# A change to a kernel

A Trainium2 kernel in Tile for eight cores. Each change is traced through the code before it is run; then its result is given, and at the end why.

## The inputs

From the reference program:

~~~python
D_MODEL = 2048
BATCH = 1
SEQ = 256
DEPTH = 2
N_MIXERS = 2
N_CONV_LAYERS = (DEPTH + 1) // 2
N_GLA_LAYERS = DEPTH // 2
CONV_WIDTH = 31
GLA_HEADS = 4
GLA_DK = D_MODEL // 2
GLA_DV = D_MODEL
GLA_HEAD_K = GLA_DK // GLA_HEADS
GLA_HEAD_V = GLA_DV // GLA_HEADS
GLA_GATE_RANK = 16
GLA_GATE_TAU = 16.0
GLA_CHUNK = 64
GLA_IN_WIDTH = 2 * GLA_DK + 2 * GLA_DV + GLA_GATE_RANK
D_FF = -(-8 * D_MODEL // (3 * 256)) * 256
N_MOD = 6
EPS = 1e-6
kernel_name = "hybrid_conformerconv_gla_sandwich_adaln"
_drawn_inputs = setup_float32
def setup_float32(seed: int = 0) -> dict:
    key = jax.random.key(0)
    ks = iter(jax.random.split(key, 32))
    D = D_MODEL
    def nrm(shape, scale):
        return jax.random.normal(next(ks), shape, jnp.float32) * scale
    def gain(shape):
        return 1.0 + nrm(shape, 0.02)
    return {
        "x": nrm((BATCH, SEQ, D), 1.0),
        "c": nrm((BATCH, D), 1.0),
        "w_ada": nrm((DEPTH, D, N_MOD * D), D ** -0.5),
        "b_ada": nrm((DEPTH, N_MOD * D), 0.02),
        "pre_mix_g": gain((DEPTH, D)),
        "post_mix_g": gain((DEPTH, D)),
        "pre_ffn_g": gain((DEPTH, D)),
        "post_ffn_g": gain((DEPTH, D)),
        "conv_w_pw1": nrm((N_CONV_LAYERS, D, 2 * D), D ** -0.5),
        "conv_b_pw1": nrm((N_CONV_LAYERS, 2 * D), 0.02),
        "conv_w_dw": nrm((N_CONV_LAYERS, CONV_WIDTH, D), CONV_WIDTH ** -0.5),
        "conv_b_dw": nrm((N_CONV_LAYERS, D), 0.02),
        "conv_ln_g": gain((N_CONV_LAYERS, D)),
        "conv_ln_b": nrm((N_CONV_LAYERS, D), 0.02),
        "conv_w_pw2": nrm((N_CONV_LAYERS, D, D), D ** -0.5),
        "conv_b_pw2": nrm((N_CONV_LAYERS, D), 0.02),
        "gla_w_in": nrm((N_GLA_LAYERS, D, GLA_IN_WIDTH), D ** -0.5),
        "gla_w_gate_up": nrm((N_GLA_LAYERS, GLA_GATE_RANK, GLA_DK), GLA_GATE_RANK ** -0.5),
        "gla_b_gate": nrm((N_GLA_LAYERS, GLA_DK), 0.02),
        "gla_norm_g": gain((N_GLA_LAYERS, GLA_DV)),
        "gla_w_out": nrm((N_GLA_LAYERS, GLA_DV, D), GLA_DV ** -0.5),
        "ffn_w_in": nrm((DEPTH, D, 2 * D_FF), D ** -0.5),
        "ffn_w_out": nrm((DEPTH, D_FF, D), D_FF ** -0.5),
    }
def setup_float32(seed=0):
    import zlib
    import numpy as np
    out = dict(_drawn_inputs(seed))
    spreads = {}
    factors = {'post_mix_g': 3.116,
     'post_ffn_g': 3.977,
     'conv_b_pw1': 4.207,
     'conv_ln_g': 3.003,
     'gla_b_gate': 8.0,
     'gla_norm_g': 179.471,
     'conv_ln_b': 4.084,
     'conv_b_pw2': 2.7}
    for name, (base, spread) in spreads.items():
        noise = np.random.default_rng([zlib.crc32(name.encode()), seed]).standard_normal(out[name].shape)
        drawn = base * np.exp(spread * noise) if base else spread * noise
        out[name] = __import__('jax').numpy.asarray(drawn.astype(out[name].dtype))
    for name, factor in factors.items():
        out[name] = (out[name] * factor).astype(out[name].dtype)
    return out
def setup_inputs():
    return {k: jnp.asarray(v).astype(jnp.bfloat16) for k, v in setup_float32(0).items()}
~~~

## The kernel

This version passes the check below. Parts that the changes do not touch are left out, as marked.

~~~python
# ... lines 1 to 6 stand in the diff
AF = mybir.ActivationFunctionType
OP = mybir.AluOpType
P = 128
D = 2048
KT = 16
FF = 704
DFF = 5632
EPS = 1e-6
def input_shard_spec():
    r8 = ("core_a", "core_b", "hbm")
    return {
        "conv_w_pw2": (None, r8, None),
        "conv_w_dw": (None, None, r8),
# ... lines 20 to 28 left out
def kernel(tc, ins, outs):
    nc = tc.nc
    out = outs[0]
    pid = nc.partition_id()
    ctx = ExitStack()
    V, S, G, T, Q = nc.vector, nc.scalar, nc.gpsimd, nc.tensor, nc.sync
    def pool(name, bufs=1, psum=False):
        kw = dict(space=bass.MemoryType.PSUM) if psum else {}
        return ctx.enter_context(tc.tile_pool(name=name, bufs=bufs, **kw))
    with ctx:
        cp = pool("const")
        wp = pool("w16", 5)
        wp8 = pool("w8", 2)
        sp = pool("work", 2)
        pmm = pool("pmm", 4, psum=True)
        psm = pool("psm", 3, psum=True)
        ptr = pool("ptr", 1, psum=True)
        def ct(name, shape, dt=F32):
            return cp.tile(shape, dt, name=name)
        modr = [[ct(f"modr{l}{c}", [P, 8, 4]) for c in range(3)] for l in range(2)]
        rv = [[ct(f"rv{s}{h}", [P, 8, 256], BF) for h in range(2)] for s in range(2)]
        hT = [[ct(f"hT{s}{h}", [P, 8, 16, 16], BF) for h in range(2)] for s in range(2)]
        cst = [ct(f"cst{h}", [8, 256]) for h in range(2)]
        gst = [ct(f"gst{h}", [8, P]) for h in range(2)]
        shared = [t[:] for g in modr + rv + hT for t in g] + [t[:] for t in cst + gst]
# ... lines 54 to 64 stand in the diff
            if len(wd) >= 3:
                tc.add_manual_dep(
                    d.ins, wd[-3].ins.name,
                    mybir.DependencyInfo(mybir.DependencyClass.Sync, mybir.DependencyReason.DATA),
                    reason="pace")
            wd.append(d)
        def kload(t, parts):
            for i in range(4):
                ks = slice(i * 4, i * 4 + 4)
                for sl, src in parts:
                    wload(t[:, ks, sl], src.rearrange("(k p) m -> p k m", p=P)[:, ks, :])
# ... lines 76 to 123 stand in the diff
        V.memset(ones_c[:], 1.0 / D)
        ones_g = ct("ones_g", [P, 1])
# ... lines 126 to 170 stand in the diff
            xh = sp.tile(shape, F32, name=f"nx{shape[1]}")[:]
            t = sp.tile(shape, F32, name=f"nt{shape[1]}")[:]
            if scale != 1.0:
                V.tensor_scalar(xh, i, 0.5 * scale, 0.5 * EPS, op0=OP.mult, op1=OP.add)
            else:
                V.tensor_scalar(xh, i, EPS, 0.5, op0=OP.add, op1=OP.mult)
            V.tensor_scalar(t.bitcast(I32), xh.bitcast(I32), 1, None, op0=OP.logical_shift_right)
            V.tensor_scalar(o.bitcast(I32), t.bitcast(I32), -1.0, MAGIC, op0=OP.mult, op1=OP.add)
            for _ in range(2):
# ... lines 180 to 206 stand in the diff
            if flip[0]:
                S.copy(o, i)
            else:
                V.tensor_copy(o, i)
        modtok = {}
        M = {}
        def ada(l, c, w=None):
            if w is None:
                w = wp.tile([P, KT, 512], BF, name="w16")
                kload(w, [(slice(0, 512), ins["w_ada"][l, :, bass.ds(pid * 512 + c * 4096, 512)])])
            ps = psm.tile([P, 4], F32, name="ps")
            for m in range(4):
                for k in range(KT):
                    T.matmul(ps[:, m:m + 1], w[:, k, m * P:(m + 1) * P], cact[:, k:k + 1], start=(k == 0), stop=(k == KT - 1))
            s = ct(f"mods{l}{c}", [P, 4])
            V.tensor_copy(s[:], ps[:])
            modtok[l, c] = send(modr[l][c][:], s[:], repeat="R p f -> S p R f")
        def modv(l, c):
# ... lines 225 to 235 left out
            elif c == 1:
                a = ct(f"G1{l}", [P, 16])
                V.tensor_tensor(a[:], lo, g(1), OP.mult)
                M["G1", l], M["B2", l] = a[:], hi
            else:
                a = ct(f"A2{l}", [P, 16])
                V.scalar_tensor_tensor(a[:], lo, 1.0, g(2), op0=OP.add, op1=OP.mult)
                b = ct(f"G2{l}", [P, 16])
                V.tensor_tensor(b[:], hi, g(3), OP.mult)
                M["A2", l], M["G2", l] = a[:], b[:]
        def bank():
            return pmm.tile([P, 4, P], F32, name="mm")
        def outproj(h, s, lhs, ksizes, rhs, scale=None):
            sb = sp.tile([P, 8, KT, 16], BF, name="big")
            nk = len(ksizes)
            for b in range(4):
                ps = bank()
                for i in range(4):
# ... lines 254 to 259 stand in the diff
                    evac(o, i)
                else:
                    sc = scale.rearrange("p (s t) -> p s t", s=8)
                    for j in range(4):
                        V.tensor_tensor(sb[:, :, b * 4 + j, :], i[:, :, j, :], sc, OP.mult)
            return send(rv[s % 2][h][:], sb[:].rearrange("p s m t -> p s (m t)"), rearrange="R p S f -> S p R f")
        def stat(sq):
            st = psm.tile([P, 256], F32, name="ps")
            for m in range(KT):
                T.matmul(st[:, :16], ones[:], sq[:, m * 16:(m + 1) * 16], start=(m == 0), stop=(m == KT - 1))
            r = sp.tile([P, 16], F32, name="rstd")
            rsqrt(r[:], st[:, :16], [P, 16])
            return r
        B3 = [P, KT, 16]
        def bt(r):
            return r[:].unsqueeze(1).to_broadcast(B3)
        def bm(v):
# ... lines 277 to 285 stand in the diff
                T.matmul(y[:], ident[:], r[:, R, :], start=(R == 0), stop=(R == 7))
            ysrc = y[:].rearrange("p (m t) -> p m t", t=16)
            if s == 0:
                yb = sp.tile(B3, F32, name="yb")
                V.tensor_tensor(yb[:], ysrc, bm(pv[:, 14:30]), OP.add)
# ... lines 291 to 305 stand in the diff
                    for i in range(8):
                        T.transpose(pt[:16, i, :], xb[:, g * 8 + i, :], ident[:])
                    evac(fo[:, g * 1024:(g + 1) * 1024], pt[:16].rearrange("p m t -> p (m t)"))
                fin = rv[0][h]
                tok = send(fin[:].rearrange("p r f -> p (r f)"), fo[:], repeat="R p f -> S (R p) f")
# ... lines 311 to 323 stand in the diff
            htok[h, s] = send(dst[:].rearrange("p r m t -> p r (m t)"), hs[:].rearrange("p m t -> p (m t)"), repeat="R p f -> S p R f")
        h0 = [None, None]
        def mod0(h):
            t = h0[h] = hT[0][h][:].rearrange("p a b c -> p (a b c)").rearrange("p (m t) -> p m t", t=P)
            a, b = M["A1", 0], M["B1", 0]
# ... lines 329 to 355 stand in the diff
            for c in range(2):
# ... lines 357 to 365 stand in the diff
            V.tensor_copy(mean[:], st[:, 0:P])
            var = sp.tile([P, P], F32, name="var")
# ... lines 368 to 426 stand in the diff
            wqk = wp.tile([P, KT, 512], BF, name="w16")
            kload(wqk, [(slice(j * 256, (j + 1) * 256), wi[:, bass.ds(hq + j * 1024, 256)]) for j in range(2)])
            wvr = wp.tile([P, KT, 512], BF, name="w16")
            kload(wvr, [(slice(j * 256, (j + 1) * 256), wi[:, bass.ds(pid * 256 + 2048 + j * 2048, 256)]) for j in range(2)])
            wo = wp8.tile([P, 2, D], BF, name="w8")
            rload(wo, ins["gla_w_out"][0], 2)
            return wqk, wvr, wo
# ... lines 434 to 448 stand in the diff
            az = sp.tile([P, 2, P], F32, name="th")
            mz = sp.tile([P, 2, P], F32, name="mz")
            for d in range(2):
                zz = pz[:, d * P:(d + 1) * P]
                S.activation(az[:, d, :], zz, AF.Abs, bias=pv[:, 10 + d:11 + d])
                V.tensor_scalar(mz[:, d, :], zz, pv[:, 10 + d:11 + d], 0.0, op0=OP.add, op1=OP.min)
            S.activation(az[:], az[:], AF.Exp, scale=-1.0)
            S.activation(az[:], az[:], AF.Ln, bias=1.0)
# ... lines 457 to 529 stand in the diff
                            T.matmul(o, Sbf[:, d, e * P:(e + 1) * P], qi[:, 2 * d + ch, :], start=False, stop=(d == 1))
                if not (h == 1 and ch == 1):
                    pS = bank()
# ... lines 533 to 595 stand in the diff
~~~

## The check

Each version is built for the chip and then run in the instruction-level simulator with its race detector on. The run must end, and the outputs must be finite and agree with the reference within bounds. A version can fail by a data race, a semaphore race, a deadlock, NaN or inf, wrong values, a read of memory that it has not written, or a refusal by the build. The simulator fills memory that was never written with NaN and refuses most reads of bytes that still belong to an earlier tile. Tile gives a tile its slot at its first write; tiles of one tag take their slots in the order in which the code first writes them, while other ready work may be reordered; a deadlock over slots is found when the kernel is built. The race detector takes semaphore waits and drains, with what follows from them, as order. Queue order serves between TensorE's matmuls and transposes, except in the row-tile case below; on another engine it does not order a compute instruction's write after an earlier compute instruction's read, whatever the distance. It also counts as data races, when nothing orders them, two engines on one PSUM bank and 32-partition quadrant, reads included; two matmuls from different row tiles of one tiling mode into one bank and quadrant; and two Pool instructions in which different Q7 cores both read or both write the same 16 partitions, the cores being counted from each operand's start partition. A wait on an engine's compute instruction covers its earlier compute instructions. Most reads of SBUF or PSUM bytes last written under another tensor's name are refused, padding included.

## Change 1, to the kernel above

~~~diff
--- before.py
+++ after.py
@@ -1,6 +1,7 @@
 import numpy as np
 from contextlib import ExitStack
 import concourse.bass as bass
+from concourse.masks import make_identity
 from concourse import mybir
 BF = mybir.dt.bfloat16
 F32 = mybir.dt.float32
@@ -54,11 +55,35 @@
         NSEM = 6 + 8 + 6 + 2 + 2 + 2
         cc = ctx.enter_context(tc.collective(replica_groups=[list(range(8))], shared_outs=shared, sems=NSEM))
         sems = list(cc.sems)
+        ctx.enter_context(tc.manual_schedule())
+        S.preload_act_table_set("silu_and_others")
         def send(dst, src, **kw):
             sem = sems.pop(0)
             return sem, cc.remote_dma_broadcast_einops(dst, src, remote_sem=sem, **kw)
         def recv(tok, t):
             cc.wait_inc(tok[0], tok[1], acquire=[t[:]])
+        sides = []
+        def side(name, gen):
+            sides.append([name, gen, 0])
+            step(sides[-1])
+        def step(e):
+            n = next(e[1], None)
+            if n is None:
+                sides.remove(e)
+            else:
+                e[2] = n
+        def tick(n=1):
+            for e in list(sides):
+                e[2] -= n
+                if e[2] <= 0:
+                    step(e)
+        def finish(name):
+            for e in [x for x in sides if x[0] == name]:
+                while e in sides:
+                    step(e)
+        def idle():
+            while sides:
+                step(min(sides, key=lambda e: e[2]))
         wd = []
         def wload(o, i):
             d = Q.dma_start(out=o, in_=i)
@@ -76,48 +101,53 @@
         def rload(t, src, n):
             for i in range(n):
                 wload(t[:, i, :], src[i * P:(i + 1) * P, :])
-        q = S
         crow = ct("crow", [KT, P], BF)
-        q.dma_start(out=crow[:], in_=ins["c"][0].rearrange("(m p) -> m p", p=P))
-        ident_f = ct("ident_f", [P, P])
-        q.dma_start(out=ident_f[:], in_=nc.inline_tensor(np.eye(P, dtype=np.float32), name="idn")[:])
+        Q.dma_start(out=crow[:], in_=ins["c"][0].rearrange("(m p) -> m p", p=P))
         w_ada00 = wp.tile([P, KT, 512], BF, name="w16")
         kload(w_ada00, [(slice(0, 512), ins["w_ada"][0, :, bass.ds(pid * 512, 512)])])
-        xf = [sp.tile([P, D], BF, name="big") for _ in range(2)]
+        rowsE = ct("rowsE", [31, 256], BF)
+        S.dma_start(out=rowsE[:], in_=ins["conv_w_dw"][0])
+        xf = sp.tile([P, 2, D], BF, name="big")
         for h in range(2):
-            q.dma_start(out=xf[h][:], in_=ins["x"][0, h * P:(h + 1) * P, :])
+            S.dma_start(out=xf[:, h, :], in_=ins["x"][0, h * P:(h + 1) * P, :])
         rowsA = ct("rowsA", [P, P], BF)
+        rowsC = ct("rowsC", [96, 2, P], BF)
+        S.dma_start(out=rowsC[:], in_=ins["b_ada"].rearrange("l (m p) -> m l p", p=P))
         for i, n in enumerate(("pre_mix_g", "post_mix_g", "pre_ffn_g", "post_ffn_g")):
-            q.dma_start(out=rowsA[i * 32:(i + 1) * 32, :], in_=ins[n].rearrange("l (m p) -> (l m) p", p=P))
+            S.dma_start(out=rowsA[i * 32:(i + 1) * 32, :], in_=ins[n].rearrange("l (m p) -> (l m) p", p=P))
+        ident = ct("ident", [P, P], BF)
+        make_identity(nc, ident[:])
+        u = ct("u", [P, 2, 30 + 256], BF)
+        G.memset(u[:, :, 0:30], 0.0)
         rowsB = ct("rowsB", [30, P], BF)
         b1 = ins["conv_b_pw1"]
-        q.dma_start(out=rowsB[0:2, :], in_=b1[0, bass.ds(pid * 256, 256)].rearrange("(m p) -> m p", p=P))
-        q.dma_start(out=rowsB[2:4, :], in_=b1[0, bass.ds(pid * 256 + D, 256)].rearrange("(m p) -> m p", p=P))
+        G.dma_start(out=rowsB[0:2, :], in_=b1[0, bass.ds(pid * 256, 256)].rearrange("(m p) -> m p", p=P))
+        G.dma_start(out=rowsB[2:4, :], in_=b1[0, bass.ds(pid * 256 + D, 256)].rearrange("(m p) -> m p", p=P))
         for i, n in enumerate(("conv_b_dw", "conv_ln_g", "conv_ln_b", "gla_b_gate", "gla_norm_g")):
-            q.dma_start(out=rowsB[4 + 2 * i:6 + 2 * i, :], in_=ins[n][0].rearrange("(m p) -> m p", p=P))
-        q.dma_start(out=rowsB[14:30, :], in_=ins["conv_b_pw2"][0].rearrange("(m p) -> m p", p=P))
-        rowsC = [ct(f"rowsC{l}", [96, P], BF) for l in range(2)]
-        for l in range(2):
-            q.dma_start(out=rowsC[l][:], in_=ins["b_ada"][l].rearrange("(m p) -> m p", p=P))
-        rowsE = ct("rowsE", [31, 256], BF)
-        q.dma_start(out=rowsE[:], in_=ins["conv_w_dw"][0])
+            G.dma_start(out=rowsB[4 + 2 * i:6 + 2 * i, :], in_=ins[n][0].rearrange("(m p) -> m p", p=P))
+        G.dma_start(out=rowsB[14:30, :], in_=ins["conv_b_pw2"][0].rearrange("(m p) -> m p", p=P))
         xo = ct("xo", [32, D], BF)
         for h in range(2):
-            q.dma_start(out=xo[h * 16:(h + 1) * 16, :], in_=ins["x"][0, bass.ds(pid * 16 + h * P, 16), :])
+            G.dma_start(out=xo[h * 16:(h + 1) * 16, :], in_=ins["x"][0, bass.ds(pid * 16 + h * P, 16), :])
         wup = ct("wup", [16, 256], BF)
-        q.dma_start(out=wup[:], in_=ins["gla_w_gate_up"][0])
+        G.dma_start(out=wup[:], in_=ins["gla_w_gate_up"][0])
         pmask = np.array([[1.0 if a // 2 == b // 2 else 0.0 for b in range(8)] for a in range(8)], np.float32)
         mk = ct("mk", [8, 1])
-        q.dma_start(out=mk[:], in_=nc.inline_tensor(pmask, name="pairmask")[bass.ds(pid, 1), :].rearrange("o r -> r o"))
+        G.dma_start(out=mk[:], in_=nc.inline_tensor(pmask, name="pairmask")[bass.ds(pid, 1), :].rearrange("o r -> r o"))
         cm = np.zeros((P, 64), np.float32)
         for j in range(P):
             cm[j, (j % 64):] = 1.0
         cmask = ct("cmask", [P, 64])
-        q.dma_start(out=cmask[:], in_=nc.inline_tensor(cm, name="causal")[:])
+        G.dma_start(out=cmask[:], in_=nc.inline_tensor(cm, name="causal")[:])
         wa = ct("wa", [P, KT, 16], BF)
-        q.dma_start(out=wa[:], in_=ins["gla_w_in"][0, :, 6144:6160].rearrange("(k p) m -> p k m", p=P))
-        ident = ct("ident", [P, P], BF)
-        V.tensor_copy(ident[:], ident_f[:])
+        G.dma_start(out=wa[:], in_=ins["gla_w_in"][0, :, 6144:6160].rearrange("(k p) m -> p k m", p=P))
+        scmask = ct("scmask", [P, 256])
+        G.memset(scmask[:], 1.0)
+        for j in range(4):
+            G.memset(scmask[:, j * 64:j * 64 + 1], 0.0)
+        scm = [ct(f"scm{h}", [P, P], BF) for h in range(2)]
+        for h in range(2):
+            G.memset(scm[h][:], 0.0)
         ones = ct("ones", [P, P], BF)
         V.memset(ones[:], 1.0 / D)
         ones_c = ct("ones_c", [P, 1])
@@ -126,45 +156,6 @@
         V.memset(ones_g[:], 1.0 / 512)
         ones8 = ct("ones8", [8, P])
         V.memset(ones8[:], 1.0)
-        mask8 = ct("mask8", [8, P])
-        V.tensor_scalar(mask8[:], ones8[:], mk[:], None, op0=OP.mult)
-        scmask = ct("scmask", [P, 256])
-        G.memset(scmask[:], 1.0)
-        for j in range(4):
-            G.memset(scmask[:, j * 64:j * 64 + 1], 0.0)
-        scm = [ct(f"scm{h}", [P, P], BF) for h in range(2)]
-        for h in range(2):
-            G.memset(scm[h][:], 0.0)
-        u = ct("u", [P, 2, 30 + 256], BF)
-        G.memset(u[:, :, 0:30], 0.0)
-        def transp(dst, rows, n, eng=None):
-            pt = ptr.tile([P, 8, P], BF, name="pt")
-            T.transpose(pt[:, 0, :n], rows, ident[:n, :n])
-            (eng or V).tensor_copy(dst, pt[:, 0, :n])
-        pt = ptr.tile([P, 8, P], BF, name="pt")
-        T.transpose(pt[:, 0, :KT], crow[:], ident[:KT, :KT])
-        cth = sp.tile([P, KT], F32, name="cth")
-        S.activation(cth[:], pt[:, 0, :KT], AF.Tanh, scale=0.5)
-        c2 = sp.tile([P, KT], F32, name="c2")
-        V.tensor_scalar(c2[:], pt[:, 0, :KT], 0.5, None, op0=OP.mult)
-        cact = ct("cact", [P, KT], BF)
-        V.scalar_tensor_tensor(cact[:], cth[:], 1.0, c2[:], op0=OP.add, op1=OP.mult)
-        gv = ct("gv", [P, P])
-        transp(gv[:], rowsA[:], P)
-        pv = ct("pv", [P, 30])
-        transp(pv[:], rowsB[:], 30)
-        bada = [ct(f"bada{l}", [P, 96]) for l in range(2)]
-        for l in range(2):
-            transp(bada[l][:], rowsC[l][:], 96)
-        wdw = ct("wdw", [P, 2, 31])
-        for c in range(2):
-            transp(wdw[:, c, :], rowsE[:, c * P:(c + 1) * P], 31)
-        hbias = ct("hbias", [P, 30])
-        V.tensor_scalar(hbias[:], pv[:], 0.5, None, op0=OP.mult)
-        diag = wp.tile([P, 2, 31, P], BF, name="w16")
-        for c in range(2):
-            for t in range(31):
-                G.tensor_scalar(diag[:, c, t, :], ident[:], wdw[:, c, t:t + 1], None, op0=OP.mult)
         I32 = mybir.dt.int32
         MAGIC = float(0x5f3759df - (1 << 22))
         def rsqrt(o, i, shape, scale=1.0):
@@ -180,27 +171,60 @@
                 V.tensor_tensor(t, o, o, OP.mult)
                 V.tensor_tensor(t, t, xh, OP.mult)
                 V.scalar_tensor_tensor(o, t, 1.5, o, op0=OP.subtract, op1=OP.mult)
-        xown = ct("xown", [P, 2, KT, 16])
-        for g in range(4):
+        def transp(dst, rows, n, eng=None):
             pt = ptr.tile([P, 8, P], BF, name="pt")
-            for i in range(4):
-                m = g * 4 + i
-                T.transpose(pt[:, i, :32], xo[:, m * P:(m + 1) * P], ident[:32, :32])
-            V.tensor_copy(xown[:, :, g * 4:(g + 1) * 4, :], pt[:, 0:4, :32].rearrange("p m (h t) -> p h m t", h=2))
+            T.transpose(pt[:, 0, :n], rows, ident[:n, :n])
+            (eng or V).tensor_copy(dst, pt[:, 0, :n])
+        pt = ptr.tile([P, 8, P], BF, name="pt")
+        T.transpose(pt[:, 0, :KT], crow[:], ident[:KT, :KT])
+        cact = ct("cact", [P, KT], BF)
+        S.activation(cact[:], pt[:, 0, :KT], AF.Silu)
+        wdw = ct("wdw", [P, 2, 31])
+        for c in range(2):
+            transp(wdw[:, c, :], rowsE[:, c * P:(c + 1) * P], 31)
+        diag = wp.tile([P, 2, 31, P], BF, name="w16")
+        for c in range(2):
+            for t in range(31):
+                if (c * 31 + t) % 4 == 3:
+                    S.activation(diag[:, c, t, :], ident[:], AF.Copy, scale=wdw[:, c, t:t + 1])
+                else:
+                    V.tensor_scalar(diag[:, c, t, :], ident[:], wdw[:, c, t:t + 1], None, op0=OP.mult)
+                if c == 0 and t == 20:
+                    pass
         xhT = [hT[1][h][:].rearrange("p a b c -> p (a b c)").rearrange("p (m t) -> p m t", t=P) for h in range(2)]
+        rs = []
         for h in range(2):
             junk = rv[1][h][:].rearrange("p a b -> p (a b)")
             ss = sp.tile([P, 1], F32, name="ss")
-            S.activation(junk, xf[h][:], AF.Square, accum_out=ss[:])
-            rs = sp.tile([P, 1], F32, name="rs")
-            rsqrt(rs[:], ss[:], [P, 1], 1.0 / D)
-            V.tensor_scalar(xf[h][:], xf[h][:], rs[:], None, op0=OP.mult)
+            S.activation(junk, xf[:, h, :], AF.Square, accum_out=ss[:])
+            r = sp.tile([P, 1], F32, name="rs")
+            rsqrt(r[:], ss[:], [P, 1], 1.0 / D)
+            V.tensor_scalar(xf[:, h, :], xf[:, h, :], r[:], None, op0=OP.mult)
             for g in range(2):
                 pt = ptr.tile([P, 8, P], BF, name="pt")
                 for i in range(8):
                     m = g * 8 + i
-                    T.transpose(pt[:, i, :], xf[h][:, m * P:(m + 1) * P], ident[:])
+                    T.transpose(pt[:, i, :], xf[:, h, m * P:(m + 1) * P], ident[:])
                 S.copy(xhT[h][:, g * 8:(g + 1) * 8, :], pt[:])
+        bada = [ct(f"bada{l}", [P, 96]) for l in range(2)]
+        for l in range(2):
+            transp(bada[l][:], rowsC[:, l, :], 96)
+        gv = ct("gv", [P, P])
+        transp(gv[:], rowsA[:], P)
+        pv = ct("pv", [P, 30])
+        transp(pv[:], rowsB[:], 30)
+        hbias = ct("hbias", [P, 30])
+        V.tensor_scalar(hbias[:], pv[:], 0.5, None, op0=OP.mult)
+        xown = ct("xown", [P, 2, KT, 16])
+        mask8 = ct("mask8", [8, P])
+        def late_setup():
+            for g in range(4):
+                pt = ptr.tile([P, 8, P], BF, name="pt")
+                for i in range(4):
+                    m = g * 4 + i
+                    T.transpose(pt[:, i, :32], xo[:, m * P:(m + 1) * P], ident[:32, :32])
+                V.tensor_copy(xown[:, :, g * 4:(g + 1) * 4, :], pt[:, 0:4, :32].rearrange("p m (h t) -> p h m t", h=2))
+            V.tensor_scalar(mask8[:], ones8[:], mk[:], None, op0=OP.mult)
         flip = [0]
         def evac(o, i):
             flip[0] ^= 1
@@ -254,6 +278,7 @@
                     m = b * 4 + i
                     for k in range(nk):
                         T.matmul(ps[:, i, :], lhs(k, m), rhs(k), start=(k == 0), stop=(k == nk - 1))
+                    tick(nk / 16)
                 o = sb[:, :, b * 4:(b + 1) * 4, :]
                 i = ps[:].rearrange("p m (s t) -> p s m t", s=8)
                 if scale is None:
@@ -277,9 +302,10 @@
             return v.unsqueeze(2).to_broadcast(B3)
         rvtok = {}
         htok = {}
-        def bound(h, s):
+        def bound(h, s, gaps=(4, 2, 2)):
             l = s // 2
             r = rv[s % 2][h]
+            yield gaps[0]
             recv(rvtok[h, s], r)
             y = psm.tile([P, 256], F32, name="ps")
             for R in range(8):
@@ -291,15 +317,17 @@
                 ysrc = yb[:]
             sq = sp.tile([P, 256], BF, name="sq")
             S.activation(sq[:], ysrc.rearrange("p m t -> p (m t)"), AF.Square)
+            t1 = sp.tile(B3, F32, name="t1")
+            V.tensor_tensor(t1[:], ysrc, bm(M["G1" if s % 2 == 0 else "G2", l]), OP.mult)
+            yield gaps[1]
             r1 = stat(sq)
-            t1 = sp.tile(B3, F32, name="t1")
-            V.tensor_tensor(t1[:], ysrc, bt(r1), OP.mult)
-            V.tensor_tensor(t1[:], t1[:], bm(M["G1" if s % 2 == 0 else "G2", l]), OP.mult)
+            V.tensor_tensor(t1[:], t1[:], bt(r1), OP.mult)
             xo_ = xown[:, h]
             V.tensor_tensor(xo_, xo_, t1[:], OP.add)
             if s == 3:
                 xb = sp.tile([P, KT, 16], BF, name="xb")
                 V.tensor_copy(xb[:], xo_)
+                yield gaps[2]
                 fo = sp.tile([16, D], BF, name="big")
                 for g in range(2):
                     pt = ptr.tile([P, 8, P], BF, name="pt")
@@ -311,13 +339,14 @@
                 recv(tok, fin)
                 Q.dma_start(out=out[0, h * P:(h + 1) * P, :], in_=fin[:].rearrange("p r f -> p (r f)"))
                 return
+            a, b = (M["A2", l], M["B2", l]) if s % 2 == 0 else (M["A1", l + 1], M["B1", l + 1])
             sq2 = sp.tile([P, 256], BF, name="sq")
             S.activation(sq2[:], xo_.rearrange("p m t -> p (m t)"), AF.Square)
+            n1 = sp.tile(B3, F32, name="yb")
+            V.tensor_tensor(n1[:], xo_, bm(a), OP.mult)
+            yield gaps[2]
             r2 = stat(sq2)
-            a, b = (M["A2", l], M["B2", l]) if s % 2 == 0 else (M["A1", l + 1], M["B1", l + 1])
-            n1 = sp.tile(B3, F32, name="yb")
-            V.tensor_tensor(n1[:], xo_, bt(r2), OP.mult)
-            V.tensor_tensor(n1[:], n1[:], bm(a), OP.mult)
+            V.tensor_tensor(n1[:], n1[:], bt(r2), OP.mult)
             hs = sp.tile(B3, BF, name="hs")
             V.tensor_tensor(hs[:], n1[:], bm(b), OP.add)
             dst = hT[s % 2][h]
@@ -329,27 +358,33 @@
             for m in range(KT):
                 V.tensor_scalar(t[:, m, :], xhT[h][:, m, :], a[:, m:m + 1], b[:, m:m + 1], op0=OP.mult, op1=OP.add)
         cvb = {}
-        def conv1(h):
+        def pw1(h):
             t0 = h * P
             ps = bank()
-            for j in range(4):
+            for j in (2, 3, 0, 1):
                 for k in range(KT):
                     T.matmul(ps[:, j, :], w_pw1[:, k, j * P:(j + 1) * P], h0[h][:, k, :], start=(k == 0), stop=(k == KT - 1))
+                tick()
             th = sp.tile([P, 2, P], F32, name="th")
             ab = sp.tile([P, 2, P], F32, name="mz")
             for j in range(2):
                 S.activation(th[:, j, :], ps[:, 2 + j, :], AF.Tanh, scale=0.5, bias=hbias[:, 2 + j:3 + j])
                 V.tensor_scalar(ab[:, j, :], ps[:, j, :], pv[:, j:j + 1], 0.5, op0=OP.add, op1=OP.mult)
-            V.scalar_tensor_tensor(u[:, :, 30 + t0:30 + t0 + P], th[:], 1.0, ab[:], op0=OP.add, op1=OP.mult)
+                V.scalar_tensor_tensor(u[:, j, 30 + t0:30 + t0 + P], th[:, j, :], 1.0, ab[:, j, :], op0=OP.add, op1=OP.mult)
+        def dwconv(h):
+            t0 = h * P
             pc = bank()
+            vb = cvb[h] = sp.tile([P, 2, P], F32, name="c")
+            vq = cvb[h, "q"] = sp.tile([P, 2, P], F32, name="ei")
             for c in range(2):
                 for t in range(31):
                     T.matmul(pc[:, c, :], diag[:, c, t, :], u[:, c, t0 + t:t0 + t + P], start=(t == 0), stop=(t == 30))
-            vb = cvb[h] = sp.tile([P, 2, P], F32, name="c")
-            vq = sp.tile([P, 2, P], F32, name="ei")
-            for c in range(2):
+                tick(2)
                 S.activation(vb[:, c, :], pc[:, c, :], AF.Identity, bias=pv[:, 4 + c:5 + c])
-            V.tensor_tensor(vq[:], vb[:], vb[:], OP.mult)
+                S.activation(vq[:, c, :], pc[:, c, :], AF.Square, bias=pv[:, 4 + c:5 + c])
+        def convln(h, gaps=(1, 3, 99)):
+            vb, vq = cvb[h], cvb[h, "q"]
+            yield gaps[0]
             st = psm.tile([P, 256], F32, name="ps")
             for c in range(2):
                 T.matmul(st[:1, 0:P], ones_c[:], vb[:, c, :], start=(c == 0), stop=(c == 1))
@@ -357,9 +392,9 @@
                 T.matmul(st[:1, P:256], ones_c[:], vq[:, c, :], start=(c == 0), stop=(c == 1))
             sb = sp.tile([1, 256], F32, name="cstat")
             V.tensor_copy(sb[:], st[:1, :])
-            cvb[h, "t"] = send(cst[h][:], sb[:], repeat="R p f -> S (R p) f")
-        def conv2(h):
-            recv(cvb[h, "t"], cst[h])
+            tok = send(cst[h][:], sb[:], repeat="R p f -> S (R p) f")
+            yield gaps[1]
+            recv(tok, cst[h])
             st = psm.tile([P, 256], F32, name="ps")
             T.matmul(st[:], ones8[:], cst[h][:], start=True, stop=True)
             mean = sp.tile([P, P], F32, name="mean")
@@ -368,59 +403,63 @@
             V.tensor_tensor(var[:], mean[:], mean[:], OP.mult)
             V.tensor_tensor(var[:], st[:, P:256], var[:], OP.subtract)
             V.tensor_scalar(var[:], var[:], 0.0, None, op0=OP.max)
-            rv_ = sp.tile([P, P], F32, name="rvar")
-            rsqrt(rv_[:], var[:], [P, P])
-            var = rv_
+            rvar = sp.tile([P, P], F32, name="rvar")
+            rsqrt(rvar[:], var[:], [P, P])
             z = sp.tile([P, 2, P], F32, name="dq")
-            V.tensor_tensor(z[:], cvb[h][:], mean[:].unsqueeze(1).to_broadcast([P, 2, P]), OP.subtract)
-            V.tensor_tensor(z[:], z[:], var[:].unsqueeze(1).to_broadcast([P, 2, P]), OP.mult)
+            V.tensor_tensor(z[:], vb[:], mean[:].unsqueeze(1).to_broadcast([P, 2, P]), OP.subtract)
+            V.tensor_tensor(z[:], z[:], rvar[:].unsqueeze(1).to_broadcast([P, 2, P]), OP.mult)
+            sl = cvb[h, "s"] = sp.tile([P, 2, P], BF, name="sl")
             for c in range(2):
-                V.tensor_scalar(z[:, c, :], z[:, c, :], hbias[:, 6 + c:7 + c], hbias[:, 8 + c:9 + c], op0=OP.mult, op1=OP.add)
-            th = sp.tile([P, 2, P], F32, name="th")
-            S.activation(th[:], z[:], AF.Tanh)
-            sl = sp.tile([P, 2, P], BF, name="sl")
-            V.scalar_tensor_tensor(sl[:], th[:], 1.0, z[:], op0=OP.add, op1=OP.mult)
+                S.activation(sl[:, c, :], z[:, c, :], AF.Silu, scale=pv[:, 6 + c:7 + c], bias=pv[:, 8 + c:9 + c])
+        def pw2(h):
+            sl = cvb[h, "s"]
             rvtok[h, 0] = outproj(h, 0, lambda k, m: w_pw2[:, k, m * P:(m + 1) * P], [P, P], lambda k: sl[:, k, :])
-        def ffnw(l):
+        def ffnw_in(l, cs=(0, 1, 2)):
             wi = []
-            for c in range(3):
+            for c in cs:
                 n = 256 if c < 2 else 192
                 w = wp.tile([P, KT, 2 * n], BF, name="w16")
                 kload(w, [(slice(j * n, (j + 1) * n), ins["ffn_w_in"][l, :, bass.ds(pid * FF + c * 256 + j * DFF, n)]) for j in range(2)])
                 wi.append(w)
+            return wi
+        def ffnw_out(l):
             wo = wp.tile([P, 4, D], BF, name="w16")
             src = ins["ffn_w_out"][l]
             rload(wo, src, 4)
             wo2 = wp8.tile([P, 2, D], BF, name="w8")
-            wload(wo2[:, 0, :], src[4 * P:5 * P, :])
-            wload(wo2[0:64, 1, :], src[5 * P:FF, :])
-            return wi, wo, wo2
-        def ffn(h, l, W):
-            wi, wo, wo2 = W
+            wload(wo2[64:P, 0, :], src[512:576, :])
+            wload(wo2[0:64, 0, :], src[576:640, :])
+            wload(wo2[64:P, 1, :], src[640:704, :])
+            return wo, wo2
+        LO, HI = slice(0, 64), slice(64, P)
+        hids = {}
+        def ffn_in(h, l, c, w):
             s = 2 * l + 1
             hx = hT[(s - 1) % 2][h]
-            recv(htok[h, s - 1], hx)
-            hid = sp.tile([P, 6, P], BF, name="hid")
-            for c in range(3):
-                n = 256 if c < 2 else 192
-                ps = bank()
-                for j in range(2):
-                    for i in range(2):
-                        mlen = min(P, n - i * P)
-                        for k in range(KT):
-                            T.matmul(ps[:mlen, 2 * j + i, :], wi[c][:, k, j * n + i * P:j * n + i * P + mlen], hx[:, :, k, :],
-                                     start=(k == 0), stop=(k == KT - 1))
-                th = sp.tile([P, 2, P], F32, name="th")
-                grp = [(slice(0, P), slice(0, 2))] if c < 2 else [(slice(0, P), slice(0, 1)), (slice(0, 64), slice(1, 2))]
-                for pp, ii in grp:
-                    ui = slice(ii.start + 2, ii.stop + 2)
-                    S.activation(th[pp, ii, :], ps[pp, ii, :], AF.Tanh, scale=0.5)
-                    V.scalar_tensor_tensor(th[pp, ii, :], th[pp, ii, :], 1.0, ps[pp, ii, :], op0=OP.add, op1=OP.mult)
-                    V.scalar_tensor_tensor(hid[pp, 2 * c + ii.start:2 * c + ii.stop, :], th[pp, ii, :], 0.5, ps[pp, ui, :], op0=OP.mult, op1=OP.mult)
+            if c == 0:
+                recv(htok[h, s - 1], hx)
+                hids[h] = sp.tile([P, 6, P], BF, name="hid")
+            hid = hids[h]
+            ps = bank()
+            for j in range(4 if c < 2 else 3):
+                for k in range(KT):
+                    T.matmul(ps[:, j, :], w[:, k, j * P:(j + 1) * P], hx[:, :, k, :], start=(k == 0), stop=(k == KT - 1))
+                tick()
+            th = sp.tile([P, 2, P], F32, name="th")
+            if c < 2:
+                S.activation(th[:], ps[:, 0:2, :], AF.Silu)
+                V.tensor_tensor(hid[:, 2 * c:2 * c + 2, :], th[:], ps[:, 2:4, :], OP.mult)
+            else:
+                for (gp, gi), (up, ui), ko in (((LO, 0), (HI, 1), 4), ((HI, 0), (LO, 2), 4), ((LO, 1), (HI, 2), 5)):
+                    S.activation(th[up, ko - 4, :], ps[gp, gi, :], AF.Silu)
+                    V.tensor_tensor(hid[up, ko, :], th[up, ko - 4, :], ps[up, ui, :], OP.mult)
+        def ffn_out(h, l, W):
+            wo, wo2 = W
+            hid = hids[h]
             def lhs(k, m):
                 ms = slice(m * P, (m + 1) * P)
-                return wo[:, k, ms] if k < 4 else (wo2[:, 0, ms] if k == 4 else wo2[0:64, 1, ms])
-            rvtok[h, s] = outproj(h, s, lhs, [P] * 5 + [64], lambda k: hid[:, k, :] if k < 5 else hid[0:64, 5, :])
+                return wo[:, k, ms] if k < 4 else (wo2[:, 0, ms] if k == 4 else wo2[HI, 1, ms])
+            rvtok[h, 2 * l + 1] = outproj(h, 2 * l + 1, lhs, [P] * 5 + [64], lambda k: hid[:, k, :] if k < 5 else hid[HI, 5, :])
         def glaw():
             hq = (pid // 2) * 256
             wi = ins["gla_w_in"][0]
@@ -434,15 +473,23 @@
         Sst = ct("Sst", [P, 2, 256])
         Sbf = ct("Sbf", [P, 2, 256], BF)
         SC = 1.0 / 16
-        def gla(h, W):
+        def proj(ps, w, c0, hx):
+            for k in range(KT):
+                T.matmul(ps, w[:, k, c0:c0 + P], hx[:, :, k, :], start=(k == 0), stop=(k == KT - 1))
+            tick()
+        GL = {}
+        def gla_proj(h, W):
             wqk, wvr, wo = W
             hx = hT[1][h]
             recv(htok[h, 1], hx)
             pa = psm.tile([P, 256], F32, name="ps")
             for k in range(KT):
                 T.matmul(pa[:16, :P], wa[:, k, :], hx[:, :, k, :], start=(k == 0), stop=(k == KT - 1))
+            tick()
             aT = sp.tile([16, P], BF, name="aT")
             V.tensor_copy(aT[:], pa[:16, :P])
+            pq = bank()
+            proj(pq[:, 0, :], wqk, 0, hx)
             pz = psm.tile([P, 256], F32, name="ps")
             for d in range(2):
                 T.matmul(pz[:, d * P:(d + 1) * P], wup[:, d * P:(d + 1) * P], aT[:], start=True, stop=True)
@@ -457,73 +504,78 @@
             V.tensor_tensor(mz[:], mz[:], az[:], OP.subtract)
             c = sp.tile([P, 4, 64], F32, name="c")
             V.tensor_tensor_scan(c[:].rearrange("p a b -> p (a b)"), scmask[:], mz[:].rearrange("p a b -> p (a b)"), 0.0, op0=OP.mult, op1=OP.add)
-            pq = bank()
-            for j in range(4):
-                for k in range(KT):
-                    T.matmul(pq[:, j, :], wqk[:, k, j * P:(j + 1) * P], hx[:, :, k, :], start=(k == 0), stop=(k == KT - 1))
-            pvv = psm.tile([P, 256], F32, name="ps")
-            for j in range(2):
-                for k in range(KT):
-                    T.matmul(pvv[:, j * P:(j + 1) * P], wvr[:, k, j * P:(j + 1) * P], hx[:, :, k, :], start=(k == 0), stop=(k == KT - 1))
-            vf = sp.tile([P, 2, P], BF, name="vf")
-            S.copy(vf[:].rearrange("p a b -> p (a b)"), pvv[:])
-            ptv = ptr.tile([P, 8, P], BF, name="pt")
-            for j in range(2):
-                T.transpose(ptv[:, j, :], vf[:, j, :], ident[:])
-            vt = sp.tile([P, 256], BF, name="vt")
-            V.tensor_copy(vt[:], ptv[:, 0:2, :].rearrange("p a b -> p (a b)"))
-            pr = psm.tile([P, 256], F32, name="ps")
-            for j in range(2):
-                for k in range(KT):
-                    T.matmul(pr[:, j * P:(j + 1) * P], wvr[:, k, 256 + j * P:256 + (j + 1) * P], hx[:, :, k, :], start=(k == 0), stop=(k == KT - 1))
-            sr = sp.tile([P, 256], F32, name="sr")
-            S.activation(sr[:], pr[:], AF.Tanh, scale=0.5)
-            V.scalar_tensor_tensor(sr[:], sr[:], 1.0, pr[:], op0=OP.add, op1=OP.mult)
-            q4 = pq[:, 0:2, :].rearrange("p d (c t) -> p (d c) t", c=2)
-            k4 = pq[:, 2:4, :].rearrange("p d (c t) -> p (d c) t", c=2)
+            for j in range(1, 4):
+                proj(pq[:, j, :], wqk, j * P, hx)
             dq = sp.tile([P, 4, 2, 32], F32, name="dq")
             c2_ = c[:].rearrange("p a (i t) -> p a i t", i=2)
             for i in range(2):
                 V.tensor_tensor(dq[:, :, i, :], c2_[:, :, i, :], c[:, :, 32 * i + 15:32 * i + 16].to_broadcast([P, 4, 32]), OP.subtract)
             S.activation(dq[:], dq[:], AF.Exp, scale=SC)
-            qs = sp.tile([P, 4, 64], BF, name="qs")
-            V.scalar_tensor_tensor(qs[:], q4, SC, dq[:].rearrange("p a i t -> p a (i t)"), op0=OP.mult, op1=OP.mult)
             ei = sp.tile([P, 4, 64], F32, name="ei")
             S.activation(ei[:], c[:], AF.Exp, scale=SC)
-            qi = sp.tile([P, 4, 64], BF, name="sl")
-            V.scalar_tensor_tensor(qi[:], q4, SC, ei[:], op0=OP.mult, op1=OP.mult)
             dk = sp.tile([P, 4, 160], F32, name="dk")
             V.tensor_tensor(dk[:, :, 0:32], c[:, :, 0:32], c[:, :, 15:16].to_broadcast([P, 4, 32]), OP.subtract)
             V.tensor_tensor(dk[:, :, 32:96], c[:], c[:, :, 47:48].to_broadcast([P, 4, 64]), OP.subtract)
             V.tensor_tensor(dk[:, :, 96:160], c[:], c[:, :, 63:64].to_broadcast([P, 4, 64]), OP.subtract)
             S.activation(dk[:], dk[:], AF.Exp, scale=-SC)
-            kk = sp.tile([P, 4, 160], BF, name="kk")
+            pvr = bank()
+            for j in range(2):
+                proj(pvr[:, j, :], wvr, j * P, hx)
+            vf = sp.tile([P, 2, P], BF, name="vf")
+            S.copy(vf[:], pvr[:, 0:2, :])
+            q4 = pq[:, 0:2, :].rearrange("p d (c t) -> p (d c) t", c=2)
+            k4 = pq[:, 2:4, :].rearrange("p d (c t) -> p (d c) t", c=2)
+            qs = sp.tile([P, 4, 64], BF, name="qs")
+            V.scalar_tensor_tensor(qs[:], q4, SC, dq[:].rearrange("p a i t -> p a (i t)"), op0=OP.mult, op1=OP.mult)
+            kk = sp.tile([P, 4, 96], BF, name="kk")
             V.tensor_tensor(kk[:, :, 0:32], k4[:, :, 0:32], dk[:, :, 0:32], OP.mult)
             V.tensor_tensor(kk[:, :, 32:96], k4, dk[:, :, 32:96], OP.mult)
-            V.tensor_tensor(kk[:, :, 96:160], k4, dk[:, :, 96:160], OP.mult)
+            kd = sp.tile([P, 4, 64], BF, name="kd")
+            V.tensor_tensor(kd[:], k4, dk[:, :, 96:160], OP.mult)
+            qi = sp.tile([P, 4, 64], BF, name="sl")
+            V.scalar_tensor_tensor(qi[:], q4, SC, ei[:], op0=OP.mult, op1=OP.mult)
+            for j in range(2, 4):
+                proj(pvr[:, j, :], wvr, j * P, hx)
+            sr = sp.tile([P, 2, P], F32, name="sr")
+            S.activation(sr[:], pvr[:, 2:4, :], AF.Exp, scale=-1.0)
+            GL[h] = (vf, qs, kk, kd, qi, ei, sr, pvr)
+        def gla_attn(h, W, gaps=(1, 1, 1, 1, 1, 3)):
+            wqk, wvr, wo = W
+            vf, qs, kk, kd, qi, ei, sr, pvr = GL[h]
+            vt = sp.tile([P, 256], BF, name="vt")
+            kdT = sp.tile([P, 2, P], BF, name="kdT")
+            ptv = ptr.tile([P, 8, P], BF, name="pt")
+            for j in range(2):
+                T.transpose(ptv[:, j, :], vf[:, j, :], ident[:])
+            for d in range(2):
+                T.transpose(ptv[:, 2 + d, :], kd[:, 2 * d:2 * d + 2, :].rearrange("p a b -> p (a b)"), ident[:])
+            V.tensor_copy(vt[:], ptv[:, 0:2, :].rearrange("p a b -> p (a b)"))
+            S.copy(kdT[:], ptv[:, 2:4, :])
             psc = psm.tile([P, 256], F32, name="ps")
-            for ch in range(2):
-                pb = 64 * ch
-                for i in range(2):
-                    n = 32 * (i + 1)
+            for i in range(2):
+                n = 32 * (i + 1)
+                o = 32 * i
+                for ch in range(2):
+                    pb = 64 * ch
                     for d in range(2):
-                        T.matmul(psc[pb:pb + n, 32 * i:32 * i + 32], kk[:, 2 * d + ch, 32 * i:32 * i + n], qs[:, 2 * d + ch, 32 * i:32 * i + 32],
+                        T.matmul(psc[pb:pb + n, o:o + 32], kk[:, 2 * d + ch, o:o + n], qs[:, 2 * d + ch, o:o + 32],
                                  start=(d == 0), stop=(d == 1))
-                    V.tensor_tensor(scm[h][pb:pb + n, pb + 32 * i:pb + 32 * i + 32], psc[pb:pb + n, 32 * i:32 * i + 32],
-                                    cmask[pb:pb + n, 32 * i:32 * i + 32], OP.mult)
-            kdT = sp.tile([P, 2, P], BF, name="kdT")
-            ptk = ptr.tile([P, 8, P], BF, name="pt")
-            kd = sp.tile([P, 4, 64], BF, name="kd")
-            G.tensor_copy(kd[:], kk[:, :, 96:160])
-            for d in range(2):
-                T.transpose(ptk[:, d, :], kd[:, 2 * d:2 * d + 2, :].rearrange("p a b -> p (a b)"), ident[:])
-            V.tensor_copy(kdT[:], ptk[:, 0:2, :])
-            po = psm.tile([P, 256], F32, name="ps")
+            for i in range(2):
+                n = 32 * (i + 1)
+                o = 32 * i
+                for ch in range(2):
+                    pb = 64 * ch
+                    V.tensor_tensor(scm[h][pb:pb + n, pb + o:pb + o + 32], psc[pb:pb + n, o:o + 32], cmask[pb:pb + n, o:o + 32], OP.mult)
+            V.tensor_scalar(sr[:], sr[:], 1.0, None, op0=OP.add)
+            V.reciprocal(sr[:], sr[:])
+            V.tensor_tensor(sr[:], sr[:], pvr[:, 2:4, :], OP.mult)
+            yield gaps[0]
+            po = psm.tile([P, 2, P], F32, name="ps")
             for ch in range(2):
                 first = h == 0 and ch == 0
                 tsl = slice(64 * ch, 64 * ch + 64)
                 for e in range(2):
-                    o = po[:, e * P + 64 * ch:e * P + 64 * ch + 64]
+                    o = po[:, e, tsl]
                     T.matmul(o, vt[:, e * P:(e + 1) * P], scm[h][:, tsl], start=True, stop=first)
                     if not first:
                         for d in range(2):
@@ -533,63 +585,101 @@
                     pSv = pS[:].rearrange("p a b -> p (a b)").rearrange("p (d e) -> p d e", d=2)
                     for d in range(2):
                         T.matmul(pSv[:, d, :], kdT[tsl, d, :], vt[tsl, :], start=True, stop=True)
+                    for d in range(2):
                         if first:
                             V.tensor_copy(Sst[:, d, :], pSv[:, d, :])
                         else:
                             V.scalar_tensor_tensor(Sst[:, d, :], Sst[:, d, :], ei[:, 2 * d + ch, 63:64], pSv[:, d, :], op0=OP.mult, op1=OP.add)
                     S.copy(Sbf[:], Sst[:])
-            osq = sp.tile([P, 256], F32, name="th")
+                yield gaps[1 + ch]
+            osq = sp.tile([P, 2, P], F32, name="th")
             S.activation(osq[:], po[:], AF.Square)
+            og = GL[h, "og"] = sp.tile([P, 2, P], BF, name="og")
+            for e in range(2):
+                V.scalar_tensor_tensor(og[:, e, :], po[:, e, :], pv[:, 12 + e:13 + e], sr[:, e, :], op0=OP.mult, op1=OP.mult)
+            yield gaps[3]
             st = psm.tile([P, 256], F32, name="ps")
             for e in range(2):
-                T.matmul(st[:1, :P], ones_g[:], osq[:, e * P:(e + 1) * P], start=(e == 0), stop=(e == 1))
+                T.matmul(st[:1, :P], ones_g[:], osq[:, e, :], start=(e == 0), stop=(e == 1))
             so = sp.tile([1, P], F32, name="cstat")
             V.tensor_copy(so[:], st[:1, :P])
             tok = send(gst[h][:], so[:], repeat="R p f -> S (R p) f")
-            og = sp.tile([P, 2, P], BF, name="og")
-            for e in range(2):
-                V.scalar_tensor_tensor(og[:, e, :], po[:, e * P:(e + 1) * P], hbias[:, 12 + e:13 + e], sr[:, e * P:(e + 1) * P], op0=OP.mult, op1=OP.mult)
+            yield gaps[5]
             recv(tok, gst[h])
             ps2 = psm.tile([P, 256], F32, name="ps")
             T.matmul(ps2[:, :P], mask8[:], gst[h][:], start=True, stop=True)
-            ro = sp.tile([P, P], F32, name="mean")
+            ro = GL[h, "ro"] = sp.tile([P, P], F32, name="mean")
             rsqrt(ro[:], ps2[:, :P], [P, P])
+        def gla_out(h, W):
+            wo = W[2]
+            og, ro = GL[h, "og"], GL[h, "ro"]
             rvtok[h, 2] = outproj(h, 2, lambda k, m: wo[:, k, m * P:(m + 1) * P], [P, P], lambda k: og[:, k, :], scale=ro[:])
-        ada(0, 0, w_ada00)
         w_pw1 = wp.tile([P, KT, 512], BF, name="w16")
         kload(w_pw1, [(slice(j * 256, (j + 1) * 256), ins["conv_w_pw1"][0, :, bass.ds(pid * 256 + j * D, 256)]) for j in range(2)])
         w_pw2 = wp8.tile([P, 2, D], BF, name="w8")
         rload(w_pw2, ins["conv_w_pw2"][0], 2)
+        ada(0, 0, w_ada00)
         modv(0, 0)
-        for h in range(2):
-            mod0(h)
-            conv1(h)
+        mod0(0)
+        mod0(1)
+        pw1(0)
+        pw1(1)
+        dwconv(0)
+        side("ln0", convln(0))
+        dwconv(1)
+        side("ln1", convln(1))
+        late_setup()
         ada(0, 1)
-        for h in range(2):
-            conv2(h)
+        modv(0, 1)
+        finish("ln0")
+        pw2(0)
+        side("b0", bound(0, 0))
+        finish("ln1")
+        pw2(1)
+        side("b1", bound(1, 0))
         ada(0, 2)
-        modv(0, 1)
         modv(0, 2)
-        W = ffnw(0)
-        for h in range(2):
-            bound(h, 0)
-        W1 = None
-        for h in range(2):
-            ffn(h, 0, W)
-            if h == 0:
-                ada(1, 0)
-                modv(1, 0)
-                W1 = glaw()
-            bound(h, 1)
-        for h in range(2):
-            gla(h, W1)
-            if h == 0:
-                ada(1, 1)
-                modv(1, 1)
-                ada(1, 2)
-                modv(1, 2)
-                W = ffnw(1)
-            bound(h, 2)
-        for h in range(2):
-            ffn(h, 1, W)
-            bound(h, 3)
+        wi = ffnw_in(0)
+        W = ffnw_out(0)
+        for c in range(3):
+            for h in range(2):
+                finish(f"b{h}")
+                ffn_in(h, 0, c, wi[c])
+        ffn_out(0, 0, W)
+        ada(1, 0)
+        modv(1, 0)
+        WG = glaw()
+        side("b0", bound(0, 1))
+        ffn_out(1, 0, W)
+        side("b1", bound(1, 1))
+        finish("b0")
+        S.preload_act_table_set("natural_log_exp_and_others")
+        gla_proj(0, WG)
+        side("at0", gla_attn(0, WG))
+        finish("b1")
+        gla_proj(1, WG)
+        finish("at0")
+        side("at1", gla_attn(1, WG))
+        gla_out(0, WG)
+        side("b0", bound(0, 2))
+        ada(1, 1)
+        modv(1, 1)
+        ada(1, 2)
+        modv(1, 2)
+        wi = ffnw_in(1)
+        W = ffnw_out(1)
+        finish("at1")
+        S.preload_act_table_set("silu_and_others")
+        gla_out(1, WG)
+        side("b1", bound(1, 2))
+        finish("b0")
+        for c in range(3):
+            ffn_in(0, 1, c, wi[c])
+        finish("b1")
+        ffn_out(0, 1, W)
+        side("b0", bound(0, 3))
+        for c in range(3):
+            ffn_in(1, 1, c, wi[c])
+        ffn_out(1, 1, W)
+        side("b1", bound(1, 3))
+        idle()
~~~

### Trace

1. The hunks in order.
   - Import `make_identity`.
   - `manual_schedule()`, an activation-table preload, and the generator helpers `side`, `tick`, `finish` and `idle`.
   - Setup loads spread over Q, S and G. `xf` becomes one `[P, 2, D]` tile under tag "big", `rowsC` becomes one tile, and `ident_f` goes.
   - `rsqrt` is kept. `cth` and `c2` go in favour of Silu. `diag` is built on S and V, and `late_setup` is added.
   - `outproj` ticks. `bound` becomes a generator with the gain multiplied before the statistic.
   - `conv1`/`conv2` become `pw1`, `dwconv`, `convln` and `pw2`.
   - `ffn` splits in two, with a new row packing for the third block.
   - `gla` splits into `gla_proj`, `gla_attn` and `gla_out`. `kk` shrinks to 96 columns.
   - The main sequence is reordered.

2. FFN packing: does the third block pair the right columns? `w` has 384 columns, gate 0..191 and up 192..383.
   - Block j=0 is gate 0..127. Block 1 is gate 128..191 on LO and up 0..63 on HI. Block 2 is up 64..127 on LO and 128..191 on HI.
   - The triples give `hid[HI,4]` = 0..63, `hid[LO,4]` = 64..127 and `hid[HI,5]` = 128..191.
   - `wo2[64:P,0]` takes rows 512..575, `wo2[0:64,0]` 576..639 and `wo2[64:P,1]` 640..703.
   - These agree. The last matmul has K=64 at row 64 in both operands, and in each bank only that 64-row tile appears beside full-array matmuls, so no two row tiles of one mode meet.

3. Weight slots under program order: can the Q stream block itself? Tag "w16" has 5 slots.
   - First writes run w_ada00, diag, w_pw1, ada01, ada02, wi0, wi1, wi2, wo, ada10, wqk, wvr, ada11, ada12, then wi0', wi1', wi2', wo'.
   - Tile 6 needs tile 1, whose reader `ada(0, 0, w_ada00)` is emitted earlier. Tile 11 (wqk) needs wi0, read for both h before `ffn_out`. Tile 16 needs wqk, finished with in `gla_proj(1, WG)`.
   - In "w8", gla's `wo` takes w_pw2's slot after `pw2(1)`, and the second `wo2` takes the first one's slot after `ffn_out(1, 0, W)`.
   - Every releaser precedes its waiter.

4. Generators and short tags: does a live tile span more than two allocations?
   - `t1` is held across a yield by b0 and b1, two slots. `yb` is consumed before the yield and `n1` then holds one slot per side.
   - PSUM `y` is last read before `yield gaps[1]`. `po` stays live in "psm" across yields, leaving two slots for the others.
   - `pvr` holds one of four "pmm" banks until `gla_attn` starts. `ei`, `sr`, `og` and `mean` have one tile per h.
   - No cycle appears.

5. Scores in `psc`: all eight matmuls now precede the reads. Order is i=0 (ch 0, ch 1), then i=1. Each pair d=0,1 closes before the next start. By the Trainium skill's PSUM page a start clears bits and not data, so the earlier columns survive. Fine.

6. Remote writes: can a peer's h broadcast hit `hT[0]` while `pw1` still reads it? The sender first needs `recv(rvtok[h, 0], r)` from all cores, and each core's part follows its `pw2`, which depends on `pw1` through both convolution sums. Ordered.

7. Space. "big" was at most `[P, 8, KT, 16]` BF, 4096 bytes. Now `xf = sp.tile([P, 2, D], BF, name="big")` is 2*2048*2 = 8192 bytes. Slots of a tag take the largest size and `sp` has bufs 2, so the tag grows from 8192 to 16384 bytes per partition. Does the total still fit?
   - Weights: 5*16384 + 2*8192 = 98304.
   - Shared: modr 6*128 = 768, rv 16384, hT 16384, cst 2048, gst 1024, together 36608.
   - Constants: crow 256, rowsE 512, rowsA 256, rowsC 512, ident 256, u 1144, rowsB 256, xo 4096, wup 512, mk 32, cmask 256, wa 512, scmask 1024, scm 512, ones 256, ones_c and ones_g 64, ones8 512, mask8 512, cact 32, wdw 248, bada 768, gv 512, pv 120, hbias 120, xown 2048, mods 192, modulation tiles about 512, Sst 2048, Sbf 1024. Sum about 19104.

8. The work pool, per buffer.
   - 1024 each: yb, t1, th, mz, c, ei, dq, sr, cstat = 9216. nx128 and nt128 add 1024.
   - 512 each: sq, hs, xb, mean, var, rvar, sl, kd, qs, vf, vt, kdT, og = 6656.
   - hid 1536, aT 256, dk 2560, kk 768. Small ones (rstd, nx16, nt16, nx1, nt1, ss, rs) 320.
   - Subtotal 22336; with big 8192 it is 30528, and two buffers make 61056.

9. Total: 98304 + 36608 + 19104 + 61056 = 215072 bytes. The Trainium skill's SBUF page gives 224 KiB less 16 KiB of descriptor scratch, about 208 KiB = 212992. That is about 2080 bytes over.
   - Does the same count admit the earlier version? Take off 8192 for big; add 1024 for kk, 512 for `ident_f` and 256 for cth and c2. That is 208672, which fits with 4320 to spare.
   - Padding of small tiles moves a few hundred bytes at most, so it does not close the gap. The shrunken `kk` and dropped `ident_f` are already counted. `rowsC` is neutral: 2*128*2 bytes equals the two old tiles.

10. Weighing. The value paths, PSUM groups, slot order and remote ordering hold where printed. The doubled "big" tag pushes the sum past the stated limit on every schedule, and allocation precedes any run. The remaining doubt is that the page's limit is approximate and a few constants are not printed. The forecast is a build refusal for lack of SBUF space.

Verdict before the run: the build refuses it (chance of passing: 40 in 100).

### Result

The version was refused by the build.

~~~text
ValueError: Not enough space for pool "work" with 59.625 kb per partition, max_allocated=0 in MemoryType.SB. There was 56.65625 kb per partition left
Pool allocated at kernel.py:44
~~~

## Trying a fix

Steps 7 and 8 found this: their 61056 bytes for two buffers of "work" are the message's 59.625 kb, against 56.65625 kb (58016 bytes) left, so 3040 bytes are missing. The one `xf` tile doubled tag "big"; two `[P, D]` tiles fit its two slots.

~~~diff
--- before.py
+++ after.py
@@ -108,7 +108,7 @@
         rowsE = ct("rowsE", [31, 256], BF)
         S.dma_start(out=rowsE[:], in_=ins["conv_w_dw"][0])
-        xf = sp.tile([P, 2, D], BF, name="big")
+        xf = [sp.tile([P, D], BF, name="big") for _ in range(2)]
         for h in range(2):
-            S.dma_start(out=xf[:, h, :], in_=ins["x"][0, h * P:(h + 1) * P, :])
+            S.dma_start(out=xf[h][:], in_=ins["x"][0, h * P:(h + 1) * P, :])
         rowsA = ct("rowsA", [P, P], BF)
         rowsC = ct("rowsC", [96, 2, P], BF)
@@ -197,13 +197,13 @@
             junk = rv[1][h][:].rearrange("p a b -> p (a b)")
             ss = sp.tile([P, 1], F32, name="ss")
-            S.activation(junk, xf[:, h, :], AF.Square, accum_out=ss[:])
+            S.activation(junk, xf[h][:], AF.Square, accum_out=ss[:])
             r = sp.tile([P, 1], F32, name="rs")
             rsqrt(r[:], ss[:], [P, 1], 1.0 / D)
-            V.tensor_scalar(xf[:, h, :], xf[:, h, :], r[:], None, op0=OP.mult)
+            V.tensor_scalar(xf[h][:], xf[h][:], r[:], None, op0=OP.mult)
             for g in range(2):
                 pt = ptr.tile([P, 8, P], BF, name="pt")
                 for i in range(8):
                     m = g * 8 + i
-                    T.transpose(pt[:, i, :], xf[:, h, m * P:(m + 1) * P], ident[:])
+                    T.transpose(pt[:, i, :], xf[h][:, m * P:(m + 1) * P], ident[:])
                 S.copy(xhT[h][:, g * 8:(g + 1) * 8, :], pt[:])
         bada = [ct(f"bada{l}", [P, 96]) for l in range(2)]
~~~

Tag "big" returns to 4096 bytes in each of two buffers, so "work" asks for 52864 bytes of the 58016 left, with 5152 to spare. Both `xf` tiles now hold all the slots until their transposes, but the next writer of the tag is the `sb` of `pw2(0)`, emitted later, so no cycle arises. The remaining risk is a second fault in the large reordering that the refusal hid; the printed paths show none. Chance of passing: 80 in 100.

The patched version passed the check.

The run confirms that the patched "work" fits and that the reordering passes with it; no hunk was tested alone, and the patched version was not run on a chip. The patch cures the fault for the check. It gives up the single `xf` tile. One `[P, 2, D]` tile in "const" would keep it but save nothing: "const" would grow by the 8192 bytes that "work" gives back, and 3040 bytes would still be missing.

## Why change 1 failed

The rule that decides the case comes from the language: tiles of one tag share `bufs` slots, each as large as the tag's largest tile. The other "big" tiles, `[P, 8, KT, 16]` and `[16, D]` in BF, need half of what the merged `xf` needs. The kernel before the change made two `[P, D]` tiles, one per slot, so the tag was no larger than `outproj` required.

On a chip. The build refuses this version, so no program exists and nothing reaches a chip.

The trace in hindsight. The forecast was right: steps 7 to 9 decided it.

Step 9's "about 2080 bytes over" is false: the build was short by 3040. Measured against the page's 212992 bytes, its estimate for everything outside "work" was 960 bytes low. Step 7's constants rest partly on left-out lines ("modulation tiles about 512"), and the split of the 960 bytes is not printed. If the same 960 applied to the earlier version, "4320 to spare" would be likely 3360.

Step 4's "`ei`, `sr`, `og` and `mean` have one tile per h" is false for the tags "ei" and "mean": `dwconv` also writes an "ei" tile and `convln` a "mean" tile, making two per h of each. No slot conflict follows, and the patched version built and passed.

The message prints the space left and not the limit, so the result shows that the approximate limit did not save the version but does not confirm the page's figure.

To carry over. When a change merges two tiles into one larger tile under a pooled tag, multiply the tag's new largest size by `bufs` and add up the pool against the space left, since the other slots grow too.
